# A change to a kernel

A Trainium2 kernel in raw Bass. Each change is traced through the code before it is run; then its result is given, and at the end why.

## The inputs

From the reference program:

~~~python
D_MODEL = 1024
BATCH = 1
SEQ = 256
DEPTH = 1
DEC_BATCH = 8
DEC_SEQ = 1
PAST_LEN = 1024
PAGE_SIZE = 128
HEAD_DIM = 64
A_HEADS = 8
A_WIDTH = A_HEADS * HEAD_DIM
A_DECAY_RANK = 64
A_ICLR_RANK = 64
A_GATE_RANK = 128
A_GN_EPS = 64e-5
B_HEADS = 8
B_KV_HEADS = 2
B_GROUP = B_HEADS // B_KV_HEADS
B_WIDTH = B_HEADS * HEAD_DIM
KV_WIDTH = B_KV_HEADS * HEAD_DIM
CMP_BLOCK = 32
CMP_HIDDEN = 128
SEL_BLOCK = 64
SEL_RATIO = SEL_BLOCK // CMP_BLOCK
TOP_N = 16
WINDOW = 512
Q_BLOCK = 128
FORCE_SCORE = 1e4
N_BUCKETS = 32
MAX_EXACT = N_BUCKETS // 2
MAX_DISTANCE = 1024
N_EXPERTS = 32
TOP_K = 4
D_FF = 1024
SWIGLU_ALPHA = 1.702
SWIGLU_LIMIT = 7.0
MOE_CHUNK = 128
NORM_EPS = 1e-6
NEG_INF = -1e30
A_COLS = (A_WIDTH, A_WIDTH, A_WIDTH, A_DECAY_RANK, A_ICLR_RANK, A_GATE_RANK)
A_PROJ = 3 * A_WIDTH + A_DECAY_RANK + A_ICLR_RANK + A_GATE_RANK
B_PROJ = B_WIDTH + 6 * KV_WIDTH + 3 * B_HEADS
GATE_PROJ = 2 * D_MODEL
MIX_COLS = (A_PROJ, B_PROJ, GATE_PROJ)
~~~

The reference program's inputs, by name, type and shape:

~~~text
x_prompt: float32 [1, 256, 1024]
x_sample: float32 [8, 1, 1024]
cache_cmp_kv: float32 [1, 80, 128, 2, 2, 64]
cache_sel_kv: float32 [1, 80, 128, 2, 2, 64]
state_win_kv: float32 [1, 8, 512, 2, 2, 64]
state_rwkv: float32 [1, 8, 8, 64, 64]
state_rwkv_shift: float32 [1, 8, 1792]
page_table: int32 [8, 8]
norm_attn: float32 [1, 1024]
w_in: float32 [1, 1024, 5144]
mu_shift: float32 [1, 1792]
w0: float32 [1, 512]
w_decay_up: float32 [1, 64, 512]
a0: float32 [1, 512]
w_iclr_up: float32 [1, 64, 512]
w_gate_up: float32 [1, 128, 512]
k_k: float32 [1, 512]
k_a: float32 [1, 512]
r_k: float32 [1, 8, 64]
ln_x_w: float32 [1, 512]
ln_x_b: float32 [1, 512]
pe_cmp_k: float32 [1, 32, 64]
pe_cmp_v: float32 [1, 32, 64]
w_cmp_k1: float32 [1, 2048, 128]
w_cmp_k2: float32 [1, 128, 64]
w_cmp_v1: float32 [1, 2048, 128]
w_cmp_v2: float32 [1, 128, 64]
rel_bias: float32 [32, 8]
w_br_a: float32 [1, 512, 1024]
w_br_b: float32 [1, 512, 1024]
w_out: float32 [1, 1024, 1024]
norm_ffn: float32 [1, 1024]
w_router: float32 [1, 1024, 32]
b_router: float32 [1, 32]
w_up: float32 [1, 32, 1024, 2048]
b_up: float32 [1, 32, 2048]
w_down: float32 [1, 32, 1024, 1024]
b_down: float32 [1, 32, 1024]
norm_final: float32 [1024]
~~~

## The kernel

This version passes the check below. Parts that the changes do not touch are left out, as marked.

~~~python
import math
from contextlib import ExitStack
import numpy as np
import concourse.bass as bass
from concourse import mybir
F32 = mybir.dt.float32
BF16 = mybir.dt.bfloat16
I32 = mybir.dt.int32
U32 = mybir.dt.uint32
ALU = mybir.AluOpType
ACT = mybir.ActivationFunctionType
AX = mybir.AxisListType.X
P = 128
D = 1024
KD = D // P
TP, TS = 256, 8
T = TP + TS
TILES = [(0, P), (P, P), (TP, TS)]
HD = 64
AP_COLS = 1792
NA_T = AP_COLS // P
QT, KVT, GT, MT = 14, 18, 24, 25
NT = 41
CH = 64
NORM_EPS, GN_EPS = 1e-6, 64e-5
NPAGE, PAGE, NB = 8, 128, 8
# ... lines 27 to 33 left out
SLOTS = 64
# ... lines 35 to 78 left out
def build(nc, a, o, scratch):
    ctx = ExitStack()
    with ctx:
        stage_sems = []
        def sem(name, lasting=False):
            s = nc.alloc_semaphore(name)
            if not lasting:
                stage_sems.append(s)
            return s
# ... lines 88 to 98 left out
        def stepper(eng, chain):
            def step(ins, signal=None):
# ... lines 101 to 103 left out
                eng.wait_ge(s.sem, s.n)
            return step
        act_chain, dve_chain, pool_chain = (Signal(n + "_step", lasting=True) for n in ("act", "dve", "pool"))
        psum = ctx.enter_context(nc.psum_tensor("bank", [P, 8, 512], F32))
        banks = [psum[:, i, :] for i in range(8)]
# ... lines 109 to 114 left out
        after = P
# ... lines 116 to 132 left out
        DEAD = -(-(BASE + 4 * (NT - MT + 12) * T + 4 * 4 * HD) // LINE) * LINE
# ... lines 134 to 160 left out
        gT, qT, yaT = sb(front, "gates_T", [P, NT - MT, T]), sb(front, "q_T", [P, 4, T]), sb(front, "yaT", [P, 4, T])
        C = {"gate": sb(front, "rw_gate", [P, 4, T]), "out_st": sb(front, "state_out", [P, 4, HD])}
        pT = sb(front, "pT", [P, MT - 4, T])
        kvtok = sb(front, "kvtok", [P, 3, 768])
# ... lines 165 to 168 left out
        outs = Signal("outputs_written", lasting=True)
# ... lines 170 to 175 left out
        def cmp_weights(sp, dst, late, done, paced=False):
            for i, name in enumerate("kv"):
                for g, gs in enumerate(halves_of):
                    if paced and i + g:
                        sp.wait_ge(done, 16 * (2 * i + g))
                    sp.dma_start(dst[gs, i], a[f"w_cmp_{name}1"][0][1024 * late:1024 * late + 1024, :].rearrange("(r d) n -> d r n", d=HD)).then_inc(done, 16)
        halves_of = (slice(0, HD), slice(HD, P))
        def state_rows(t, u):
            c0 = HD // 2 * HD * (u // 2)
            return t.rearrange("b h i j -> (b h) (i j)")[u % 2::2, c0:c0 + HD // 2 * HD]
        def filled(bank, n):
            for _ in range(n):
# ... lines 188 to 199 stand in the diff
            C["raw"] = [z.rearrange("p (t c) -> p t c", t=2) for z in (xf[:, 0:2048], late[:, 0:2048])]
            C["w_in"], C["idx_ok"] = sem("cmp_w_in", True), sem("block_rows_ready", True)
            C["raw_in"] = [sem(f"blocks_in{i}", True) for i in range(8)]
# ... lines 203 to 207 left out
            with ExitStack() as st:
                ps = sb(st, "shifted", [P, NA_T, T])
                ar = sb(st, "rw_at_rt", [P, 2, 4, T])
                q = {"gate": C["gate"], "k2": sb(st, "rw_k2", [P, 4, T])}
# ... lines 212 to 220 left out
        def project(ps, ar, q, wc, av, br, vt, ktt, r, k, v):
            with nc.Block() as block, ExitStack() as st:
                hT = C["hT"]
# ... lines 224 to 227 left out
                later = C["w1"][:].rearrange("p a b c -> p (a b c)")
# ... lines 229 to 231 left out
                omm, mp = sb(st, "one_minus_mu", [P, NA_T]), sb(st, "prev_times_mu", [P, NA_T, TS])
                smc = sb(st, "sample_columns", [P, 6, 4 * TS])
                sample_cols = lambda i: smc[:, i, :].rearrange("p (b m) -> p m b", m=4)
                flat = lambda z: z[:].rearrange("p a b c -> p (a b c)")
                shift_rows = flat(av)[0:TS, 0:AP_COLS]
# ... lines 237 to 247 left out
                w_in = [sem(f"w_in{i}") for i in range(3)]
# ... lines 249 to 254 left out
                kvp, kv_ok, shp, sh_ok = sem("kv_turned"), sem("kv_ready"), sem("shift_turned"), sem("shift_ready")
# ... lines 256 to 265 left out
                hA = kvtok[:].rearrange("p a b -> p (a b)")[:, 0:KD * T].rearrange("p (k t) -> p k t", k=KD)
                attn_gain, eps, all_ones = sb(st, "attn_gain", [P, KD]), sb(st, "norm_eps", [P, 1]), sb(st, "all_ones", [P, P])
                diag, scale = sb(st, "scale_diag", [P, T]), sb(st, "token_scale", [P, T])
# ... lines 269 to 271 left out
                def _(sp):
                    sp.dma_start(masks[:, 0:P], a["c_masks"][:, 0:P]).then_inc(id_in, 16)
                    sp.dma_start(x[0:TS, 2, :], a["x_sample"][:, 0, :]).then_inc(x_in[2], 16)
                    sp.dma_start(x[:, 0, :], a["x_prompt"][0, 0:P, :]).then_inc(x_in[0], 16)
                    sp.dma_start(x[:, 1, :], a["x_prompt"][0, P:TP, :]).then_inc(x_in[1], 16)
                    for g, ts in enumerate(groups):
# ... lines 278 to 287 left out
                            sp.wait_ge(proj, sum(len(ts2) for ts2 in groups[:g - 2]))
                        sp.dma_start(w[:, g % 3, :, 0:n],
                                     a["w_in"][0][:, c_of(ts[0]):c_of(ts[0]) + n].rearrange("(k p) n -> p k n", p=P)).then_inc(w_in[g % 3], 16)
                    for t in range(2):
# ... lines 292 to 306 stand in the diff
                    for name, n in (("norm_attn", 8), ("mu_shift", 14), ("w0", 4), ("a0", 4), ("k_k", 4), ("k_a", 4), ("r_k", 4)):
                        src = a[name][0].flatten() if len(a[name].shape) > 2 else a[name][0]
                        pool.dma_start(rows[PRM[name]:PRM[name] + n, :], src.rearrange("(r c) -> r c", c=P)).then_inc(prm_in, 16)
                    for kc in range(KD):
                        if kc == 0:
# ... lines 312 to 314 left out
                        nc.gpsimd.tensor_tensor(hT[:, kc, :], hA[:, kc, :], scale[:], ALU.mult).then_inc(hT_ok, 1)
# ... lines 316 to 322 left out
                    pool.wait_ge(w_in[last % 3], 16 * (last // 3 + 1))
                    pool.dma_start(o["win_s"][0, :, 0:511].rearrange("b (u v) a g d -> b u (v a g d)", u=7),
# ... lines 325 to 327 left out
                def _(act):
# ... lines 329 to 341 left out
                    def rooted(i, t):
                        n = TILES[t][1]
                        act.wait_ge(sq, i + 1)
                        nc.scalar.activation(ss[0:n, t:t + 1], ss[0:n, t:t + 1], ACT.Sqrt, bias=eps[0:n, 0:1], scale=1.0 / D).then_inc(root, 1)
                    act.wait_ge(ag_in, 16)
                    for kc in range(1, KD, 2):
                        act.wait_ge(hTp, kc + 1)
                        nc.scalar.activation(hA[:, kc, 0:TP], banks[turn_bank[kc % 4]][:, 0:TP], ACT.Copy, scale=attn_gain[:, kc:kc + 1]).then_inc(hA_a, 1)
# ... lines 350 to 356 left out
                    def evicted(lo, hi):
                        for i in range(lo, hi):
# ... lines 359 to 362 left out
                    def lora_out(i):
# ... lines 364 to 370 left out
                        else:
                            ins = nc.scalar.activation(q["gate"][:, m, :], src, ACT.Copy)
                        ins.then_inc(lev, 1)
                    act.wait_ge(ps_ok.sem, 2)
                    nc.scalar.activation(act_in[0:64, 0, :], ps[0:64, 12, :], ACT.Tanh).then_inc(lin, 1)
# ... lines 376 to 391 left out
                    nc.scalar.activation(ar[:, 1, :, 0:TP], cum[:, :, 0:TP], ACT.Exp, scale=-decay).then_inc(exps, 1)
                    nc.scalar.activation(q["bt"][:, :, 0:TP], cum[:, :, 0:TP], ACT.Exp, scale=decay).then_inc(exps, 1)
                    nc.scalar.activation(ar[:, 0, :, 0:TP], ar[:, 0, :, 0:TP], ACT.Exp, scale=-decay).then_inc(exps, 1)
                    nc.scalar.activation(sample_cols(0), sig[:, :, TP:T], ACT.Exp, scale=-decay).then_inc(exps, 1)
                    evicted(17, 25)
                    for i, dst in enumerate((vt, av[:, :, 0, :], br[:, :, 0, :], ktt)):
# ... lines 398 to 400 left out
                        nc.scalar.activation(dst[:, 8:16, :], banks[aux[(2 * i + 1) % 4]].rearrange("p (c f) -> p c f", f=HD), ACT.Copy).then_inc(tk_a, 1)
                @block.vector
                def _(dve):
# ... lines 404 to 411 left out
                    tt_(hA[:, :, TP:T], banks[7][:, NA_T * TS:(NA_T + KD) * TS].rearrange("p (k t) -> p k t", t=TS),
                        attn_gain[:].unsqueeze(2).to_broadcast([P, KD, TS]), ALU.mult).then_inc(hA_d, 1)
                    for kc in range(0, KD, 2):
                        dve.wait_ge(hTp, kc + 1)
                        nc.vector.tensor_scalar(hA[:, kc, 0:TP], banks[turn_bank[kc % 4]][:, 0:TP], attn_gain[:, kc:kc + 1], None, ALU.mult).then_inc(hA_d, 1)
# ... lines 417 to 422 left out
                    nc.vector.tensor_copy(scale[:], banks[1][:, 0:T]).then_inc(sc_ok, 1)
                    dve.wait_ge(sc_ok, 1)
                    def evicted_raw(lo, hi):
                        for i in range(lo, hi):
                            dve.wait_ge(proj, i + 1)
                            tt_(tile_of(tiles[i]), banks[2 + i % 4][:, 0:T], scale[:], ALU.mult).then_inc(evict, 1)
# ... lines 429 to 483 left out
                    for i in range(6):
                        dve.wait_ge(kvp, i + 1)
                        n = TILES[i // 2][1]
                        nc.vector.tensor_copy(kvtok[0:n, i // 2, 384 * (i % 2):384 * (i % 2) + 384], banks[aux[i % 4]][0:n, 0:384]).then_inc(kv_ok, 1)
# ... lines 488 to 492 left out
                    for i, dst in enumerate((vt, av[:, :, 0, :], br[:, :, 0, :], ktt)):
# ... lines 494 to 496 left out
                        nc.vector.tensor_copy(dst[:, 0:8, :], banks[aux[(2 * i) % 4]].rearrange("p (c f) -> p c f", f=HD)).then_inc(tk_d, 1)
                @block.tensor
                def _(pe):
# ... lines 500 to 507 left out
                    def raw_ready(kc):
                        pe.wait_ge(*((hA_a, kc // 2 + 1) if kc % 2 else (hA_d, kc // 2 + 2)))
# ... lines 510 to 528 left out
                    def projected(lo, hi):
                        for i in range(lo, hi):
# ... lines 531 to 533 left out
                            if j == groups[g][0]:
                                pe.wait_ge(w_in[g % 3], 16 * (g // 3 + 1))
# ... lines 536 to 539 left out
                            for kc in range(KD):
                                if i == 0:
                                    raw_ready(kc)
                                mm = mmul(banks[2 + i % 4][0:n, 0:T], w[:, g % 3, kc, c:c + n], (hA if i < RAW else hT)[:, kc, :], start=(kc == 0), stop=(kc == KD - 1))
# ... lines 544 to 575 left out
                    for i in range(6):
# ... lines 577 to 579 left out
                        else:
                            pe.wait_ge(kv_ok, i - 3)
# ... lines 582 to 584 left out
                    pe.wait_ge(kv_ok, 3)
                    pe.wait_ge(smc_ok, 5)
                    for i in range(6):
                        for u in range(4):
                            g, gs = u % 2, halves_of[u % 2]
                            c0, n = (HD * g, HD) if i < 5 else (HD * g + HD // 2 * (u // 2), HD // 2)
                            mm = mmul(banks[aux[2]][32 * u:32 * u + 32, HD * i:HD * i + n], smc[gs, i, :], ident[gs, c0:c0 + n],
# ... lines 592 to 594 left out
                    for i, src in enumerate((v, ar[:, 0], sig, ia)):
                        for tt in range(2):
# ... lines 597 to 600 left out
                            else:
                                pe.wait_ge(kv_ok, (5, 6, 0, 4)[2 * i + tt])
# ... lines 603 to 608 left out
        def rwkv_chunks(ar, q, bk, wc, av, br, vt, ktt, r, v):
            with nc.Block() as block, ExitStack() as st:
# ... lines 611 to 615 left out
                Dg = gT[:].rearrange("p a b -> p (a b)")[:, 0:16 * HD].rearrange("p (a b) -> p a b", b=HD)
# ... lines 617 to 624 left out
                dg_ok, mtd, mt_ok, rt_ok = Signal("decay_diag_ready"), sem("transition_done"), sem("transition_ready"), sem("rt_ready")
# ... lines 626 to 632 left out
                @block.sync
                def _(sp):
                    for u in range(4):
# ... lines 636 to 641 stand in the diff
                @block.scalar
                def _(act):
                    copy = lambda dst, src: nc.scalar.activation(dst, src, ACT.Copy)
# ... lines 645 to 680 left out
                def _(dve):
# ... lines 682 to 725 left out
                    for c in range(1, 4):
                        cs = slice(4 * c, 4 * c + 4)
                        both = banks[c - 1].rearrange("p (m c f) -> p m c f", m=4, c=2)
                        dve.wait_ge(mtd, c)
# ... lines 730 to 740 left out
                def _(pe):
# ... lines 742 to 812 left out
                    def added(lo, lh, rh, start, ok):
                        for tt in range(2):
                            for b, g, gs in both_parts:
                                mm = mmul(banks[lo + tt][gs, HD * b:HD * b + HD], lh[gs, 8 * tt + b, :], rh[gs, 8 * tt + b, :],
# ... lines 817 to 830 left out
                    for c in range(1, 4):
# ... lines 832 to 835 left out
                        mm.then_inc(mtd, 1)
                    added(6, br[:, :, 0, :], wu[:, :, 1, :], False, nd)
                    added(4, wu[:, :, 1, :], br[:, :, 1, :], False, None)
                    for c in range(1, 4):
# ... lines 840 to 844 left out
                        for m in range(4):
                            for gs in halves_of:
                                lo = HD * (4 * (c % 2) + m)
                                mm = mmul(banks[3][gs, lo:lo + HD], MTr[gs, 4 * c + m, :], NS[gs, 4 * c - 4 + m, :], start=True, stop=True)
# ... lines 849 to 851 left out
                        for m in range(4):
                            for gs in halves_of:
                                lo = HD * (4 * (c % 2) + m)
                                mm = mmul(banks[4 + c // 2][gs, lo:lo + HD], NS[gs, 4 * c - 4 + m, :], ar[gs, 1, m, CH * c:CH * c + CH],
# ... lines 856 to 862 left out
                    filled(banks[6], 2)
# ... lines 864 to 866 left out
        def attend():
            with ExitStack() as st:
                sel = sb(st, "sel_rows", [P, NB, 2, 4, 256])
                rows = sb(st, "sel_row_ids", [P, 16], U32)
                spare = pT[:, 0:10, :].rearrange("p a b -> p (a b)")
                sc_ = {"Q": spare[:, 0:TS * 32].rearrange("p (b h) -> p b h", b=TS), "bias": spare[:, 256:256 + PAST + 1],
# ... lines 873 to 881 left out
                compress(sel, rows, qg, hot, B0, B1, gtok, bin_)
                attend_prompt(sel, rows, qg, B0, B1, gtok, sc_, sel_in, bin_)
                br_in = [sem(f"branch_{n}_w_in") for n in "ab"]
                attend_samples(sel, qg, B1, sc_, sel_in, br_in)
                merge(sel, br_in)
        def compress(sel, rows, qg, hot, B0, B1, gtok, bin_):
            with nc.Block() as block, ExitStack() as st:
# ... lines 889 to 894 stand in the diff
                gl = spare[:, 0:4 * T].rearrange("p (a b c) -> p a b c", a=2, b=2)
                e = spare[:, NF:NF + 4 * T].rearrange("p (m t) -> p m t", m=4)
                sS, vec, val, sa, ysm, s_in, wkv_out = (C[z] for z in ("sS", "vec", "val", "sa", "ysm", "s_in", "wkv_out"))
# ... lines 898 to 904 left out
                w1 = [C["w1"], sb(st, "w_cmp1_late", [P, 2, 16, P])]
# ... lines 906 to 913 left out
                turned, fl_a, fl_d, hid = sem("pair_turned"), sem("pair_ready_act"), sem("pair_ready_dve"), sem("hidden_done")
                extra_ok, pe_ok, gl_ok, kc, vc = sem("prompt_pairs_ready"), sem("pe_bias_ready"), sem("hidden_ready"), sem("kc_done"), sem("vc_done")
# ... lines 916 to 922 left out
                def _(sp):
# ... lines 924 to 930 left out
                    cmp_weights(sp, w1[1], 1, w_late)
# ... lines 932 to 934 left out
                    b = scratch["bias"].tensor
                    sp.dma_start(B0, bass.AP(b, P, [[1, P], [NX, 8], [1, P]])).then_inc(bin_, 16)
                    sp.dma_start(B1[:], bass.AP(b, P, [[1, P], [NX, 8], [1, TP]])).then_inc(bin_, 16)
# ... lines 938 to 945 stand in the diff
                def _(pool):
                    for p in range(2, 8):
                        cmp_piece(pool, p)
# ... lines 949 to 951 left out
                    for m in range(4):
                        pool.wait_ge(aff, m + 1)
                        step(nc.gpsimd.tensor_tensor(y[:, m, :], y[:, m, :], bonus[:, m, :], ALU.add))
                        step(nc.gpsimd.tensor_tensor(yaT[:, m, :], y[:, m, :], C["gate"][:, m, :], ALU.mult))
                @block.scalar
                def _(act):
                    copy = lambda dst, src: nc.scalar.activation(dst, src, ACT.Copy)
                    for kv in range(2):
                        copy(extra[:, kv, :, 0:NCB], tile_of(KVT + kv)[:, 0:TP].rearrange("p (n r) -> p r n", n=NCB)).then_inc(extra_ok, 1)
                    for b in range(NR // 2):
                        r = 2 * b
                        act.wait_ge(turned, r + 1)
# ... lines 964 to 969 left out
                        for i in (i for i, at in enumerate(at_half) if at // 2 == b and i in on_act):
                            act.wait_ge(setd, i + 1)
                            if i < 7:
                                nc.scalar.activation(qg[:, i - 3, :], banks[3][:, 0:T], ACT.Copy, scale=SCALE).then_inc(set_a, 1)
                            elif i == 8:
                                copy(y[:, :, TP:T], banks[3][:, 0:4 * TS].rearrange("p (m t) -> p m t", m=4)).then_inc(set_a, 1)
# ... lines 976 to 984 left out
                            nc.scalar.activation(e[:, m, :], y[:, m, :], ACT.Square).then_inc(sqr, 1)
                    act.wait_ge(pe_ok, 2)
                    for kv in range(2):
# ... lines 988 to 993 stand in the diff
                    tt_ = nc.vector.tensor_tensor
                    w_, kk_, b_, k_, r_ = (vec[:, i, :] for i in range(5))
                    def sample_half(task):
# ... lines 997 to 1027 left out
                    for b in range(NR // 2):
                        r = 2 * b + 1
                        dve.wait_ge(turned, r + 1)
# ... lines 1031 to 1063 left out
                    dve.wait_ge(kc, 1)
# ... lines 1065 to 1069 left out
                def _(pe):
                    mmul = nc.tensor.matmul
                    pe.wait_ge(C["w_in"], 96)
                    def layer1(r):
# ... lines 1074 to 1076 left out
                        for kv in range(2):
                            for g, gs in enumerate(halves_of):
                                mmul(banks[4 + 2 * kv + g][:, 0:T + 1], w1[r // 16][gs, kv, r % 16, :], fl[gs, 2 * (r % 4) + kv, :],
                                     start=(r == 0), stop=(r == NR - 1)).then_inc(hid, 1)
                    def setup(i):
# ... lines 1082 to 1097 left out
                        elif i == 8:
                            pe.wait_ge(y_parts.sem, 2)
                            for u in range(4):
                                us, to = slice(32 * u, 32 * u + 32), 64 * (u % 2) + 32 * (u // 2)
                                mm = mmul(banks[3][to:to + 32, 0:4 * TS].rearrange("p (m b) -> p m b", m=4), ysm[us, :],
# ... lines 1103 to 1109 left out
                    for b in range(NR // 2):
                        if b % 2 == 0:
                            pe.wait_ge(C["raw_in"][b // 2], 32)
                        for r in (2 * b, 2 * b + 1):
                            if r >= 3:
                                pe.wait_ge((fl_a, fl_d)[(r - 3) % 2], 2 * ((r - 3) // 2) + 1)
                            for kv in range(2):
                                for t in range(2):
                                    c0 = 256 * (r % 4) + P * kv
                                    mm = nc.tensor.transpose(banks[r % 3][:, TP * kv + P * t:TP * kv + P * t + P], raw[b // 2][:, t, c0:c0 + P], ident)
                            mm.then_inc(turned, 1)
# ... lines 1121 to 1123 left out
                            layer1(2 * b - 2)
                            layer1(2 * b - 1)
                        if 2 * b + 1 in at_half:
# ... lines 1127 to 1133 stand in the diff
                    mm.then_inc(kc, 1)
                    pe.wait_ge(gl_ok, 4)
                    for t, (t0, n) in enumerate(TILES):
# ... lines 1137 to 1143 stand in the diff
                pc = sb(st, "cmp_p", [P, 2, 4, 2, NCB])
                cmx, cden = sb(st, "cmp_max", [P, 16]), sb(st, "cmp_den", [P, 16])
                pcT = x[0:NCB].rearrange("p a b -> p (a b)")[:, 0:2048].rearrange("p (u t) -> p u t", u=16)
                s_sb = sb(st, "scores", [P, 4, 2, TP])
                mx, den, cf = sb(st, "row_max", [P, 16, 2]), sb(st, "row_sum", [P, 16, 2]), sb(st, "coef", [P, 16, 2])
                pTs = sb(st, "probsT", [P, 4, 512])
                cin = sem("at_cols_in")
                cs, cx, cxe, cp, cpd, cpe = (sem("c_" + n) for n in ("scores", "sub", "exp", "p", "turned", "pT_ready"))
# ... lines 1152 to 1159 stand in the diff
                gate_bank = lambda t: banks[4 + t % 2] if t < AHEAD else banks[6 + t % 2]
# ... lines 1161 to 1167 stand in the diff
                    sp.dma_start(sc_["bias"], bass.AP(scratch["bias"].tensor, ZERO, [[0, 16], [NX, 8], [1, PAST + 1]])).then_inc(sc_["in"], 16)
                    sp.wait_ge(cin, 16)
                @block.gpsimd
                def _(pool):
# ... lines 1172 to 1181 left out
                    for s in range(NB):
                        pool.wait_ge(mtd, s + 1)
                        for c in range(2):
                            pool.indirect_dma_start(sel[:, s, c].rearrange("p r n -> p (r n)"), None, src,
                                                    bass.IndirectOffsetOnAxis(ap=rows[:, 2 * s + c:2 * s + c + 1], axis=0)).then_inc(sel_in[s], 16)
                @block.scalar
                def _(act):
                    def gate(t):
                        act.wait_ge(mtd, t + 1)
                        nc.scalar.activation(gT[:, t, :], gate_bank(t)[:, 0:T], ACT.Tanh, scale=0.5).then_inc(mte, 1)
# ... lines 1192 to 1197 left out
                    def turned(i):
                        nk = P * (units[i][1] + 1)
                        act.wait_ge(td, i + 1)
# ... lines 1201 to 1207 stand in the diff
                        gate(t)
                    exps(0)
                    exps(1)
                    for i in range(16):
# ... lines 1212 to 1214 left out
                        if i >= 1 and tile_beside[i - 1] != tile_beside[i]:
                            gate(tile_beside[i - 1])
                        turned(i)
                    gate(tile_beside[15])
# ... lines 1219 to 1281 left out
                    output(6)
                    output(7)
                @block.tensor
                def _(pe):
# ... lines 1286 to 1299 stand in the diff
                                c = 16 * r + 8 * tt
                                mm = mmul(banks[6 + g][:, c:c + 8], qg[gs, r, P * tt:P * tt + P], KcT[gs, TP:T], start=True, stop=True)
                    mm.then_inc(cs, 1)
                    for t in range(1, AHEAD - 1):
                        gate(t, 0, KD)
# ... lines 1305 to 1333 left out
                    def values(j):
# ... lines 1335 to 1341 left out
                        for br in range(2):
                            for kt in range(tt + 1):
                                c = P * ((tt + 1) * br + kt)
                                for odd, gs in enumerate(halves_of):
                                    mm = mmul(banks[4 + g][gs, 0:P], kvtok[:, kt, 384 + 256 * br + HD * g:384 + 256 * br + HD * g + HD],
# ... lines 1347 to 1349 left out
                    gate(AHEAD - 1, 0, KD)
                    pe.wait_ge(cpe, 4)
                    pe.wait_ge(mte, AHEAD)
                    for i in range(16):
                        if i % 2 == 0 and i < 14:
                            scores(i + 2)
                        lo, n = (0, KD) if i < 8 else (KD // 2 * (i % 2), KD // 2)
                        gate(tile_beside[i], lo, lo + n // 2)
                        turn(i)
                        gate(tile_beside[i], lo + n // 2, lo + n)
# ... lines 1360 to 1363 left out
        def attend_samples(sel, qg, B1, sc_, sel_in, br_in):
            with nc.Block() as block, ExitStack() as st:
# ... lines 1366 to 1368 left out
                win2, win_x = (z.rearrange("p a b -> p (a b)")[:, 0:2048].rearrange("p (s c n) -> p s c n", s=2, c=4) for z in (C["hT"][:], x[:]))
                win = [win4[:, s] for s in range(NB - 4)] + [win2[:, s] for s in range(2)] + [win_x[:, s] for s in range(2)]
                spare = pT[:, 0:10, :].rearrange("p a b -> p (a b)")
                parts = spare[:, 1281:1281 + 16 * HD].rearrange("p (a d) -> p a d", d=HD)
                flat = C["w1"][:].rearrange("p a b c -> p (a b c)")
# ... lines 1374 to 1377 left out
                group, jg, hmask, one_b = const[:, 0:P], const[:, P:P + 4], const[:, P + 4:P + 12], const[0:TS, P + 46:2 * P + 46]
# ... lines 1379 to 1383 left out
                gate, gates8 = sb(st, "s_gate", [P, 3]), sb(st, "s_gates8", [P, 3, 8])
# ... lines 1385 to 1387 left out
                w_in = [sem(f"win_in{j}") for j in range(2)]
                own_d, own_ok = sem("own_rows_done"), sem("own_rows_ready")
                misc, turned, ev_a, ev_d, acc = (sem("s_" + n) for n in ("misc_scores", "k_turned", "kT_act", "kT_dve", "scores_added"))
# ... lines 1391 to 1400 left out
                n_d = lambda u: u + 1 - n_a(u)
                @block.sync
                def _(sp):
# ... lines 1404 to 1411 stand in the diff
                        sp.wait_ge(w_in[j], 16 * 4)
                @block.scalar
                def _(act):
                    copy = lambda dst, src: nc.scalar.activation(dst, src, ACT.Copy)
                    for u in by_act:
                        act.wait_ge(turned, u + 1)
# ... lines 1418 to 1434 left out
                def _(dve):
# ... lines 1436 to 1444 left out
                    step(nc.vector.reduce_sum(gate[:], gates8[:], axis=AX))
                    for u in range(0, 20, 2):
                        dve.wait_ge(turned, u + 1)
# ... lines 1448 to 1490 left out
                    step(tt_(cf[:], cf[:], gate[:], ALU.mult))
# ... lines 1492 to 1506 left out
                def _(pe):
                    mmul = nc.tensor.matmul
                    pe.wait_ge(c_in, 32)
                    mmul(banks[0][:, 0:2 * P].rearrange("p (i c) -> p i c", i=2), one_b, kvtok[0:TS, 2, 256:768].rearrange("p (i a c) -> p i a c", i=2, a=2)[:, :, 1, :],
                         start=True, stop=True)
                    mmul(banks[0][:, 2 * P:2 * P + 24], one_b, sc_["gtok"][0:TS, 2, :], start=True, stop=True).then_inc(own_d, 1)
# ... lines 1513 to 1523 left out
                    def turn(gi):
                        j, c = groups[gi]
                        for k in range(4):
# ... lines 1527 to 1529 left out
                            else:
                                pe.wait_ge(w_in[j], 16 * 4)
# ... lines 1532 to 1540 left out
                            mm.then_inc(turned, 1)
# ... lines 1542 to 1593 left out
        def merge(sel, br_in):
            with nc.Block() as block, ExitStack() as st:
# ... lines 1596 to 1610 left out
                def _(sp):
# ... lines 1612 to 1617 left out
                    for dst, src in ((gain[:], bass.AP(a["norm_final"].tensor, 0, [[0, P], [1, D]])),
# ... lines 1619 to 1622 left out
                        sp.dma_start(dst, src).then_inc(R["in"], 16)
                    sp.wait_ge(outs.sem, 16 * 9)
# ... lines 1625 to 1635 left out
                def _(act):
                    nc.scalar.activation(root_w[:], ident[:, 0:1], ACT.Sqrt)
                    for m in range(KD):
                        act.wait_ge(od, m + 1)
                        nc.scalar.activation(xT[:, m, :], banks[m % 2][:, 0:T], ACT.Copy, scale=0.5).then_inc(oe, 1)
# ... lines 1641 to 1725 left out
        def route(st):
# ... lines 1727 to 1758 left out
            def act_routes(act):
# ... lines 1760 to 1765 left out
                def rows_out(i):
# ... lines 1767 to 1771 left out
                    nc.scalar.activation(h[t][0:n, cols], row_banks[i][0:n, :], ACT.Copy, scale=ss[0:n, t:t + 1]).then_inc(h_ok, 1)
# ... lines 1773 to 1786 left out
            def dve_routes(dve):
# ... lines 1788 to 1796 left out
                ts_(ss[0:TS, 2:3], means(2, 3, TS), NORM_EPS, None, ALU.add).then_inc(ms, 1)
# ... lines 1798 to 1893 left out
            def pool_routes(pool):
                pool.wait_ge(S["rows_stored"], 48)
                pool.wait_ge(first_d, 1)
                nc.gpsimd.tensor_copy(B["kept_samples"], h[2][0:TS, :]).then_inc(S["kept"], 1)
# ... lines 1898 to 1965 left out
        def expert_tiles(B, S, st, sp_routes, pool_routes, act_routes, dve_routes, pe_routes, gains, dve_routes_more, pool_routes_more, pe_routes_more):
# ... lines 1967 to 1982 left out
            def summed(eng, again, i):
                if again:
                    eng.wait_ge(added, 6 * MORE)
                else:
                    eng.wait_ge(S["added"], 6 * (NEXP - 1) + 2 * i + 2)
# ... lines 1988 to 1998 left out
            with nc.Block() as block:
                @block.sync
                def _(sp):
# ... lines 2002 to 2032 left out
                    def further(c, e, first):
                        if not first:
                            sp.wait_ge(down_done, c)
                        for k in range(8):
                            sp.dma_start(slot_of(k), a["w_up"][0][bass.ds(e, 1), P * k:P * k + P, :].rearrange("e p n -> (e p) n")).then_inc(w_in, 16)
                            sp.dma_start(slot_of(8 + k // 2)[:, D * (k % 2):D * (k % 2) + D],
                                         a["w_down"][0][bass.ds(e, 1), P * k:P * k + P, :].rearrange("e p n -> (e p) n")).then_inc(w_in, 16)
# ... lines 2040 to 2044 left out
                    for t in norm_order:
                        t0, n = TILES[t]
                        sp.wait_ge(y_ok[t], 1)
                        dst = o["y_p"][0, t0:t0 + n, :] if t < 2 else o["y_s"][:, 0, :]
                        sp.dma_start(dst, y_out[t][0:n]).then_inc(outs.sem, 16)
                        outs.n += 16
                    sp.wait_ge(win_copied, 16)
                    sp.wait_ge(outs.sem, outs.n)
                @block.gpsimd
                def _(pool):
# ... lines 2055 to 2081 left out
                    def sample_gained(again):
                        summed(pool, again, 0)
                        nc.gpsimd.tensor_tensor(gained, x[0:TS, 2, :], gain[0:TS, :], ALU.mult).then_inc(z_ok, 1)
# ... lines 2085 to 2090 left out
                def _(act):
                    act_routes(act)
                    def turned_h(e):
                        act.wait_ge(S["h_turned"], e + 1)
                        nc.scalar.activation(B["hT"][:].rearrange("p a b -> p (a b)"), banks[7][:], ACT.Copy).then_inc(S["hT_ready"], 1)
                    def sigmoid(e):
                        act.wait_ge(S["g_ready"], e + 1)
                        nc.scalar.activation(B["sig"][:], B["g"][:], ACT.Sigmoid, scale=1.702).then_inc(S["sig_ready"], 1)
# ... lines 2099 to 2127 left out
                    def further(c, e, first):
                        act.wait_ge(g_ready, c + 1)
                        nc.scalar.activation(B["sig"][:], B["g"][:], ACT.Sigmoid, scale=1.702).then_inc(sig_ready, 1)
                        act.wait_ge(h_turned, c + 1)
                        copy(B["hT"][:].rearrange("p a b -> p (a b)"), banks[7]).then_inc(hT_ready, 1)
                        act.wait_ge(down_done, c + 1)
                        copy(y[:], banks[4]).then_inc(y_ready, 1)
                    def norm(again):
                        for i, t in enumerate(norm_order):
# ... lines 2137 to 2140 left out
                            nc.scalar.activation(ss[0:n, again, t:t + 1], ss[0:n, again, t:t + 1], ACT.Sqrt, bias=eps[0:n, 0:1], scale=1.0 / D).then_inc(root, 1)
                        act.wait_ge(z_ok, again + 1)
                        act.wait_ge(s_ok, again + 1)
                        nc.scalar.activation(y_out[2][0:TS], gained, ACT.Copy, scale=ss[0:TS, again, 2:3]).then_inc(y_ok[2], 1)
# ... lines 2145 to 2150 left out
                def _(dve):
# ... lines 2152 to 2160 left out
                    def adds(e, wait, to):
                        if wait:
                            dve.wait_ge(S["added"], 6 * e)
                        for i, (t, bank) in enumerate(to):
                            n = TILES[t][1]
                            dve.wait_ge(S["comb"], 3 * e + i // 2 + 1)
                            dst = x[0:n, t, 512 * (i % 2):512 * (i % 2) + 512]
                            nc.vector.tensor_tensor(dst, banks[bank][0:n, :], dst, ALU.add).then_inc(S["added"], 1)
# ... lines 2169 to 2209 left out
                        nc.vector.tensor_tensor(B["own"][:], R["num"][:, 1:SLOTS + 1].unsqueeze(1).to_broadcast([P, 3, SLOTS]),
                                                B["place"][:, :, bass.ds(e, 1)].to_broadcast([P, 3, SLOTS]), ALU.is_equal).then_inc(S["own_ready"], 1)
# ... lines 2212 to 2233 left out
                    def norm(again):
                        for i, t in enumerate(norm_order):
                            n, scale = TILES[t][1], ss[0:TILES[t][1], again, t:t + 1]
                            dve.wait_ge(root, 3 * again + i + 1)
                            if t == 2:
                                nc.vector.reciprocal(scale, scale).then_inc(s_ok, 1)
                            else:
                                step(nc.vector.reciprocal(scale, scale))
                                nc.vector.scalar_tensor_tensor(y_out[t][0:n], x[0:n, t, :], scale, gain[0:n, :], ALU.mult, ALU.mult).then_inc(y_ok[t], 1)
# ... lines 2243 to 2246 left out
                    def further(c, e, first):
# ... lines 2248 to 2269 left out
                        for i, (t, bank) in enumerate(sums):
                            n = TILES[t][1]
                            dst = x[0:n, t, 512 * (i % 2):512 * (i % 2) + 512]
                            nc.vector.tensor_tensor(dst, banks[bank][0:n, :], dst, ALU.add).then_inc(added, 1)
# ... lines 2274 to 2276 left out
                def _(pe):
# ... lines 2278 to 2310 left out
                    def upper_bias(e):
                        pe.wait_ge(S["pick_up"], e + 1)
                        for n in (0, 2, 1, 3):
                            lo, es = SLOTS * (n % 2), slice(NEXP * (n // 2), NEXP * (n // 2) + NEXP)
# ... lines 2315 to 2333 left out
                    def up(e, wait, back, late=False, first_pair=None, e_ninth=False, tables=None):
# ... lines 2335 to 2339 left out
                        for k in range(KD):
# ... lines 2341 to 2354 left out
                            for n in range(4):
                                lo = SLOTS * (n % 2)
# ... lines 2357 to 2430 left out
                    def further(c, e, first):
# ... lines 2432 to 2439 left out
                        pe.wait_ge(w_in, 256 * (c + 1))
                        for n in range(4):
                            lo = SLOTS * (n % 2)
# ... lines 2443 to 2453 left out
                        for n in range(2):
                            lo = SLOTS * n
# ... lines 2456 to 2501 left out
~~~

## The check

Each version is built for the chip and then run in the instruction-level simulator with its race detector on. The run must end, and the outputs must be finite and agree with the reference within bounds. A version can fail by a data race, a semaphore race, a deadlock, NaN or inf, wrong values, a read of memory that it has not written, or a refusal by the build. The simulator fills memory that was never written with NaN and refuses most reads of bytes that still belong to an earlier tile. The race detector takes semaphore waits and drains, with what follows from them, as order. Queue order serves between TensorE's matmuls and transposes, except in the row-tile case below; on another engine it does not order a compute instruction's write after an earlier compute instruction's read, whatever the distance. It also counts as data races, when nothing orders them, two engines on one PSUM bank and 32-partition quadrant, reads included; two matmuls from different row tiles of one tiling mode into one bank and quadrant; and two Pool instructions in which different Q7 cores both read or both write the same 16 partitions, the cores being counted from each operand's start partition. A wait on an engine's compute instruction covers its earlier compute instructions. Most reads of SBUF or PSUM bytes last written under another tensor's name are refused, padding included.

## Change 1, to the kernel above

~~~diff
--- before.py
+++ after.py
@@ -188,12 +188,18 @@
                 nc.tensor.matmul(bank[:, 0:2 * P], ident, masks[:, 0:2 * P], start=True, stop=True)
         def gate_weights(sp, g):
             c0 = 3096 + 256 * g
-            sp.dma_start(C["gate_w"][:, g % 2], a["w_in"][0][:, c0:c0 + 256].rearrange("(k p) n -> p k n", p=P)).then_inc(C["gate_in"][g % 2], 16)
+            sp.dma_start(C["gate_w"][g], a["w_in"][0][:, c0:c0 + 256].rearrange("(k p) n -> p k n", p=P)).then_inc(C["gate_in"][g if g < 2 else 2 + g % 2], 16)
+        def gate_weights_here(eng, g):
+            eng.wait_ge(C["gate_in"][g if g < 2 else 2 + g % 2], 16 * max(1, g // 2))
+        def gate_products(t, lo, hi, bank):
+            for kc in range(lo, hi):
+                mm = nc.tensor.matmul(bank[:, 0:T], C["gate_w"][t // 2][:, kc, P * (t % 2):P * (t % 2) + P], C["hT"][:, kc, :], start=(kc == 0), stop=(kc == KD - 1))
+            return mm
         def rwkv():
             C["w1"], C["w2"] = sb(front, "w_cmp1", [P, 2, 16, P]), sb(front, "w_cmp2", [P, 2, HD])
             C["idx"] = sb(front, "block_rows", [P, 8, 2], U32)
-            C["gate_w"] = C["w1"][:].rearrange("p a b c -> p (a b c)").rearrange("p (r k n) -> p r k n", r=2, k=KD)
-            C["gate_in"] = [sem(f"gate_w_in{i}", True) for i in range(2)]
+            C["gate_in"] = [sem(f"gate_w_in{i}", True) for i in range(4)]
+            C["gate_done"], C["gate_ready"] = sem("merge_gate_done", True), sem("merge_gate_ready", True)
             C["hT"] = sb(front, "hT", [P, KD, T])
             xf = x[:].rearrange("p a b -> p (a b)")
             late = gT[:].rearrange("p a b -> p (a b)")
@@ -292,15 +298,6 @@
                         sp.dma_start(pages[:, t:t + 1],
                                      bass.AP(a["page_table"].tensor, 32 * t, [[1, 32], [0, 4], [1, 1]])).then_inc(pg_in, 16)
                     sp.dma_start(cols8[:], a["c_cols"][:, 4:12]).then_inc(pg_in, 16)
-                    sp.wait_ge(kv_ok, 6)
-                    for b, name in enumerate(("cmp", "sel", "win")):
-                        for t in range(2):
-                            sp.dma_start(o[name + "_p"][0, 0, P * t:P * t + P].rearrange("t a g d -> t (a g d)"),
-                                         kvtok[:, t, 256 * b:256 * b + 256]).then_inc(outs.sem, 16)
-                        dst = o["win_s"][0, :, 511] if name == "win" else o[name + "_s"][0, :, 0]
-                        sp.dma_start(dst.rearrange("t a g d -> t (a g d)"),
-                                     kvtok[0:TS, 2, 256 * b:256 * b + 256]).then_inc(outs.sem, 16)
-                    outs.n += 16 * 9
                 @block.gpsimd
                 def _(pool):
                     pool.dma_start(shift_rows, a["state_rwkv_shift"][0]).then_inc(sh_in, 16)
@@ -636,6 +633,13 @@
                         sp.dma_start(sS[32 * u:32 * u + 32].rearrange("p i j -> p (i j)"), state_rows(a["state_rwkv"][0], u)).then_inc(s_in, 16)
                     sp.wait_ge(s_in, 16 * 4)
                     cmp_weights(sp, C["w1"], 0, C["w_in"], paced=True)
+                    for b, name in enumerate(("cmp", "sel", "win")):
+                        for t in range(2):
+                            sp.dma_start(o[name + "_p"][0, 0, P * t:P * t + P].rearrange("t a g d -> t (a g d)"),
+                                         kvtok[:, t, 256 * b:256 * b + 256]).then_inc(outs.sem, 16)
+                        dst = o["win_s"][0, :, 511] if name == "win" else o[name + "_s"][0, :, 0]
+                        sp.dma_start(dst.rearrange("t a g d -> t (a g d)"),
+                                     kvtok[0:TS, 2, 256 * b:256 * b + 256]).then_inc(outs.sem, 16)
                     sp.wait_ge(C["w_in"], 64)
                     for i, n_ in enumerate("kv"):
                         sp.dma_start(C["w2"][:, i], a[f"w_cmp_{n_}2"][0]).then_inc(C["w_in"], 16)
@@ -889,6 +893,8 @@
                 room = sel[:].rearrange("p a b c d -> p (a b c d)")
                 C["raw"] += [room[:, 2048 * i:2048 * i + 2048].rearrange("p (t c) -> p t c", t=2) for i in range(6)]
                 raw, w2 = C["raw"], C["w2"]
+                ring2 = C["w1"][:].rearrange("p a b c -> p (a b c)").rearrange("p (r k n) -> p r k n", r=2, k=KD)
+                C["gate_w"] = [room[:, 2048:4096].rearrange("p (k n) -> p k n", k=KD)] + [ring2[:, g % 2] for g in range(1, (NT - MT) // 2)]
                 spare = room[:, 6 * 2048:8 * 2048]
                 NF = 8 * (T + 1)
                 fl = spare[:, 0:NF].rearrange("p (b c) -> p b c", b=8)
@@ -938,8 +944,10 @@
                     sp.wait_ge(s_parts.sem, 2)
                     for u in range(4):
                         sp.dma_start(state_rows(o["wkv_s"][0], u), sS[32 * u:32 * u + 32].rearrange("p i j -> p (i j)")).then_inc(wkv_out, 16)
+                    sp.wait_ge(turned, 16)
+                    gate_weights(sp, 0)
                     sp.wait_ge(hid, 64)
-                    for g in range(2):
+                    for g in (1, 2):
                         gate_weights(sp, g)
                     sp.wait_ge(wkv_out, 16 * 6)
                 @block.gpsimd
@@ -988,6 +996,8 @@
                         for g in range(2):
                             nc.scalar.activation(gl[:, kv, g, :], banks[4 + 2 * kv + g][:, 0:T], ACT.Gelu_apprx_tanh,
                                                  bias=peb[:, kv:kv + 1]).then_inc(gl_ok, 1)
+                    act.wait_ge(C["gate_done"], 1)
+                    nc.scalar.activation(gT[:, 0, :], banks[2][:, 0:T], ACT.Tanh, scale=0.5).then_inc(C["gate_ready"], 1)
                 @block.vector
                 def _(dve):
                     step = stepper(dve, dve_chain)
@@ -1127,7 +1137,8 @@
                             setup(at_half.index(2 * b + 1))
                     layer1(NR - 2)
                     layer1(NR - 1)
-                    filled(banks[2], 4)
+                    gate_weights_here(pe, 0)
+                    gate_products(0, 0, KD, banks[2]).then_inc(C["gate_done"], 1)
                     pe.wait_ge(gl_ok, 2)
                     for g in range(2):
                         mm = mmul(banks[0][HD * g:HD * g + HD, 0:T], w2[:, 0, :], gl[:, 0, g, :], start=True, stop=True)
@@ -1137,7 +1148,6 @@
                         for g in range(2):
                             mm = mmul(banks[1][0:n, P * t + HD * g:P * t + HD * g + HD], gl[:, 1, g, t0:t0 + n], w2[:, 1, :], start=True, stop=True)
                     mm.then_inc(vc, 1)
-                    filled(banks[2], 2)
         def attend_prompt(sel, rows, qg, B0, B1, gtok, sc_, sel_in, bin_):
             with nc.Block() as block, ExitStack() as st:
                 cseen = sb(st, "cmp_seen", [P, 2, 2, NCB])
@@ -1152,8 +1162,7 @@
                 sd, se_, ex, td, te, od, oe = (sem("p_" + n) for n in ("scores", "ready", "exps", "turned", "pT_ready", "out", "out_ready"))
                 weighted = sem("p_weighted")
                 units = [(2 * rp + r + 4 * g, tt) for rp in range(2) for tt in range(2) for r in range(2) for g in range(2)]
-                w, w_in = C["gate_w"], C["gate_in"]
-                mtd, mte = sem("merge_gate_done"), sem("merge_gate_ready")
+                mtd, mte = C["gate_done"], C["gate_ready"]
                 pc_ok = Signal("cmp_p_cleared")
                 NG, AHEAD = NT - MT, 4
                 tile_beside = [AHEAD + i if i < 8 else AHEAD + 8 + (i - 8) // 2 for i in range(16)]
@@ -1161,7 +1170,7 @@
                 @block.sync
                 def _(sp):
                     sp.dma_start(cseen[:], a["c_cmp_seen"]).then_inc(cin, 16)
-                    for g in range(2, NG // 2):
+                    for g in range(3, NG // 2):
                         sp.wait_ge(mtd, 2 * (g - 1))
                         gate_weights(sp, g)
                     sp.dma_start(sc_["const"][:], a["c_samples"]).then_inc(sc_["in"], 16)
@@ -1201,7 +1210,6 @@
                         if i >= 4:
                             act.wait_ge(od, (i - 4) // 4 * 2 + i % 2 + 1)
                         nc.scalar.activation(pTs[:, i % 4, 0:2 * nk], banks[2 + i % 2][:, 0:2 * nk], ACT.Copy).then_inc(te, 1)
-                    gate(0)
                     act.wait_ge(cx, 1)
                     nc.scalar.activation(pc[:].rearrange("p a b c d -> p (a b c d)"), pc[:].rearrange("p a b c d -> p (a b c d)"), ACT.Exp).then_inc(cxe, 1)
                     for t in range(1, AHEAD):
@@ -1286,14 +1294,12 @@
                     mmul = nc.tensor.matmul
                     def gate(t, lo, hi):
                         if lo == 0:
-                            pe.wait_ge(w_in[t // 2 % 2], 16 * (t // 4 + 1))
+                            gate_weights_here(pe, t // 2)
                             if t >= 2 and t != AHEAD and t != AHEAD + 1:
                                 pe.wait_ge(mte, t - 1)
-                        for kc in range(lo, hi):
-                            mm = mmul(gate_bank(t)[:, 0:T], w[:, t // 2 % 2, kc, P * (t % 2):P * (t % 2) + P], C["hT"][:, kc, :], start=(kc == 0), stop=(kc == KD - 1))
+                        mm = gate_products(t, lo, hi, gate_bank(t))
                         if hi == KD:
                             mm.then_inc(mtd, 1)
-                    gate(0, 0, KD)
                     for r in range(4):
                         for tt in range(2):
                             for g, gs in enumerate(halves_of):
@@ -1404,8 +1410,8 @@
                     for s in range(NB):
                         sp.dma_start(win[s].rearrange("p c n -> p (c n)"),
                                      a["state_win_kv"][0, s].rearrange("(p c) a g d -> p (c a g d)", p=P)).then_inc(w_in[s // 4], 16)
-                    sp.wait_ge(turned, 16)
                     for i, n in enumerate("ab"):
+                        sp.wait_ge(turned, 8 * i + 8)
                         for c in range(4):
                             sp.dma_start(sel[:, 4 * i + c, :, :, 0:P], a[f"w_br_{n}"][0][P * c:P * c + P, :].rearrange("p (a b n) -> p a b n", a=2, b=4)).then_inc(br_in[i], 16)
                     for j in range(2):
~~~

### Trace

1. The diff, hunk by hunk.
- Helpers: `gate_weights` targets `C["gate_w"][g]`, with four `gate_in` semaphores instead of two. `gate_weights_here` and `gate_products` are new. `gate_done` and `gate_ready` become lasting.
- `project`, sync: nine output DMAs from `kvtok` go, with `sp.wait_ge(kv_ok, 6)` and `outs.n += 16 * 9`.
- `rwkv_chunks`, sync: the nine DMAs return, after `cmp_weights`.
- `compress`: `C["gate_w"]` is a list, entry 0 in `room[:, 2048:4096]`, the others in `ring2` over `w1`. Sync loads groups 0, 1 and 2. ACT writes `gT[:, 0, :]` from bank 2. PE computes gate tile 0 in bank 2 in place of `filled`.
- `attend_prompt`: group loads start at 3, gate 0 is gone, and `mtd`/`mte` are the lasting pair.
- `attend_samples`: the one wait `turned >= 16` becomes 8 and then 16.

2. Semaphore counts. `(NT - MT) // 2` is 8 groups. Group 0 uses semaphore 0 and group 1 semaphore 1, both waited at 16. Groups 2, 4, 6 use semaphore 2, waited at 16, 32, 48 (`16 * max(1, g // 2)`). Groups 3, 5, 7 use semaphore 3 with the same values. Can group 4's increment help group 2's wait? Group 4 is issued after `mtd >= 6`, and tile 5 comes after PE's wait for group 2. Two loads never share a semaphore in flight.

3. Ring slots. `gate_w[1]` is ring slot 1, `gate_w[2]` slot 0, `gate_w[3]` slot 1, `gate_w[7]` slot 1. Group 3 replaces group 1 (tiles 2, 3) after `mtd >= 4`. Group 4 replaces tiles 4, 5 after `mtd >= 6`. Group 7 replaces group 5 (tiles 10, 11) after `mtd >= 12`. The first loads into `w1` wait for `hid >= 64`: four increments per `r`, so `r` 0 to 15 have finished with `w1[0]`, and later ones read `w1_late`. Closed.

4. Group 0's place. `room[:, 2048:4096]` is `raw[3]`, 2048 elements, matching 8 x 256. PE reads it for `b` 6 and 7, thus `r` 12 to 15. `sp.wait_ge(turned, 16)` is reached by `r = 15`, after PE's wait on `raw_in[3]` for the old load. Who overwrites it later? The gather into `sel[:, 1]` covers elements 2048 to 4095 and waits `mtd >= 2`, when tiles 0 and 1 are complete. Sample 0's gather now passes at once on `mtd >= 1`, but covers `raw[2]`, used only in the earlier block. All are views of the one tensor `sel`.

5. Tile 0 in bank 2. Transposes use `banks[r % 3]`, the last in bank 2 being `r = 29`. Could its DVE read still run? The removed `filled(banks[2], 4)` wrote this bank and all its quadrants at the same point of the PE queue, and `layer1(29)` had already needed the evicted operand; its own wait lines are left out. `gate_products` starts at `kc == 0` and stops at 7, so there is one accumulation group. ACT reads after `gate_done >= 1`, and the second `filled` on this bank is removed, so no PE write meets that read. The Trainium skill (PSUM) makes two engines on one bank and quadrant an error; here the semaphore separates them, while the later PE writes go to banks 0 and 1.

6. Operands and destination of tile 0. `hT` is finished in `project` and still used by later gates, so its contents live through `compress`. `gT[:, 0, :]` overlaps `raw[1]`, read by PE for `r` 4 to 7, before the instruction that raises `gate_done`. Output width 264 fp32 fits a bank.

7. Can `compress` stall? PE now waits for group 0 before `kc`. Sync reaches that load after `s_parts >= 2` and `turned >= 16`. `turned` needs nothing from group 0. The printed `y_parts` wait lies inside PE's loop, ahead of the new wait. The increments of `s_parts` are left out, so that edge cannot be fully read. ACT's new wait comes after its four Gelu steps, and PE raises `gate_done` before it needs `gl_ok`. No cycle appears.

8. Counts in `attend_prompt`. Both counters enter at 1. ACT runs gates 1, 2, 3 and so on, and `gate(1)` waits `mtd >= 2`. PE's `gate(2)` waits `mte >= 1`; bank 4 has no gate 0 in it. `gate(3)` waits `mte >= 2`, tile 1's eviction from bank 5. `pe.wait_ge(mte, AHEAD)` needs tiles 0 to 3. Consistent.

9. The moved `kvtok` reads. The block boundary follows all six `kv_ok` copies. Could something in `rwkv_chunks` or later overwrite the columns? In the old version these DMAs started earlier, and the first printed wait on `outs.sem` is in `merge`; no printed line between writes `kvtok`. `merge` still waits 144, a literal that the nine DMAs deliver.

10. `outs.n`. The new block does not restore `outs.n += 16 * 9`. In the printed lines, the end adds 16 for each of three y outputs, so `sp.wait_ge(outs.sem, outs.n)` asks for 48 instead of 192. The value is at least 144 since `merge`, so the wait passes at once, without covering the y DMAs. By the Trainium skill (DMA), only the full increment says that data has landed; this wait no longer says so. Is it a failure here? No instruction reads y afterwards, and no printed line reuses `y_out` after the last store. The 48 is already guaranteed by the ordered wait for 144, so no y increment is needed to meet it. It is a real weakness, and whether the checker objects to an early wait over twelve DMA increments is uncertain.

11. Branch weights. For `i = 0` the DMAs write K columns `0:P` of `sel[:, 0:4]` after `turned >= 8`; for `i = 1`, `sel[:, 4:8]` after 16. Each `turn(gi)` raises `turned` four times, so 8 means two groups. This is safe if both chunks of samples 0 to 3 come first. `groups` is left out. The old bound of 16 puts all selected rows in the first four groups, and `w_in[j]` pairs `j` with a half of the samples, which fits an order by half but does not prove it.

12. Weighing. The ring, the bank and the counters close. The riskiest new access, group 0 in `raw[3]`, closes by `sp.wait_ge(turned, 16)` on one side and `pool.wait_ge(mtd, s + 1)` on the other. Open are the short final wait, which could be reported as a semaphore race, and the hidden order of `groups`, which could give a data race. The short wait would be the likelier fault, but neither is certain to fail. The forecast leans narrowly to a pass.

Verdict before the run: it passes the check (chance of passing: 57 in 100).

### Result

The version failed with a semaphore race.

~~~text
SemaphoreRace: The program ends on core 0 but no engine of the core is ordered after these semaphore increments. Wait for each on core 0 before the program ends (a plain Pool drain also waits for Pool's own DMAs):
  semaphore $113 outputs_written: SP (I-5191) (incremented it to 160), SP (I-5193) (incremented it to 176), SP (I-5195) (incremented it to 192)
~~~

## Why change 1 failed

Another version passed the same check. Against the failing version:

~~~diff
--- before.py
+++ after.py
@@ -640,6 +640,7 @@
                         dst = o["win_s"][0, :, 511] if name == "win" else o[name + "_s"][0, :, 0]
                         sp.dma_start(dst.rearrange("t a g d -> t (a g d)"),
                                      kvtok[0:TS, 2, 256 * b:256 * b + 256]).then_inc(outs.sem, 16)
+                    outs.n += 16 * 9
                     sp.wait_ge(C["w_in"], 64)
                     for i, n_ in enumerate("kv"):
                         sp.dma_start(C["w2"][:, i], a[f"w_cmp_{n_}2"][0]).then_inc(C["w_in"], 16)
~~~

`outs.n` is a Python count kept while the kernel is built. The change moved the nine `kvtok` output DMAs from `project` to `rwkv_chunks`, deleted `outs.n += 16 * 9` from `project` and did not restore it in `rwkv_chunks`. At the end only `outs.n += 16`, three times, is printed, so the final `sp.wait_ge(outs.sem, outs.n)` asks for 48 where the semaphore ends at 192.

`merge` has waited on the literal `16 * 9` = 144, so 48 is met at once. The three y stores raise `outputs_written` to 160, 176 and 192, exactly the increments the message lists. No engine is ordered after them when the program ends. The rule is the message's: each DMA increment must be waited for on the core before the end (a plain Pool drain also waits for Pool's own DMAs).

The one added line, `outs.n += 16 * 9`, makes the last wait 192. It cures the fault: the wait again covers all twelve DMAs.

On a chip the program's own guarantee is gone too. By the Trainium skill's DMA page only the full increment says that the data has landed, so the SP stream can end with y stores in flight. Whether the runtime's end of kernel would still cover them is open; not run on a chip.

The trace in hindsight. Step 10 found the missing line and the arithmetic, 48 against 192, and then discounted it. It asked "Is it a failure here?" and answered that "No instruction reads y afterwards", as if a wait served only a later reader inside the kernel. It also tested whether a y increment was needed to meet 48, which is a different question from whether anything waits for the y increments. Step 12 then wrote of the short wait and the order of `groups` that "neither is certain to fail" and forecast a pass.

The printed code showed the purpose: `sp.wait_ge(outs.sem, outs.n)` follows the last stores, and the other stores also end in waits, such as `sp.wait_ge(wkv_out, 16 * 6)` and `sp.wait_ge(win_copied, 16)`. The fault holds on every schedule, since both 48 and 144 are fixed numbers.

The second open point, step 11's order of `groups`, is no fault that the check met: the passing version keeps the same `8 * i + 8` waits.

To carry over. When DMAs that increment a semaphore move, check that the build-time count feeding the final wait moves with them, and compare that wait with the total of all increments. A final wait that falls short of the last stores is a failure in itself if no other wait (or, for Pool's own DMAs, a plain Pool drain) covers them, even if nothing in the kernel reads them.
